# A change to a kernel

A Trainium2 kernel in raw Bass. Each change is traced through the code before it is run; then its result is given, and at the end why.

## The inputs

From the reference program:

~~~python
D_MODEL = 1024
BATCH = 1
SEQ = 1024
DEPTH = 1
DEC_BATCH = 8
DEC_SEQ = 1
PAST_LEN = 8192
PAGE_SIZE = 128
E_CONV = D_MODEL
E_POOL = D_MODEL
CONV_WIDTH = 31
CONV_BUF = CONV_WIDTH - 1
POOL_WINDOWS = (2, 4, 8, 16)
N_POOL_GROUPS = len(POOL_WINDOWS)
POOL_GROUP = E_POOL // N_POOL_GROUPS
POOL_BUF = max(POOL_WINDOWS) - 1
N_BRANCH = 2
D_IN = 3 * E_CONV + 2 * E_POOL + N_BRANCH * D_MODEL
RMS_EPS = 1e-6
LN_EPS = 1e-5
kernel_name = "conv_pool_gated_hybrid_step"
_drawn_inputs = setup_inputs
def setup_inputs(seed: int = 0) -> dict:
    key = jax.random.key(seed)
    ks = jax.random.split(key, 24)
    f32 = jnp.float32
    nrm = lambda k, s, sc: jax.random.normal(k, s, f32) * sc
    return {
        "x_prompt": nrm(ks[0], (BATCH, SEQ, D_MODEL), 1.0),
        "x_sample": nrm(ks[1], (DEC_BATCH, DEC_SEQ, D_MODEL), 1.0),
        "state_conv": nrm(ks[2], (DEPTH, DEC_BATCH, CONV_BUF, E_CONV), 1.0),
        "state_pool": nrm(ks[3], (DEPTH, DEC_BATCH, POOL_BUF, E_POOL), 1.0),
        "c_prompt": nrm(ks[4], (BATCH, D_MODEL), 1.0),
        "c_sample": nrm(ks[5], (DEC_BATCH, D_MODEL), 1.0),
        "w_ada": nrm(ks[6], (DEPTH, D_MODEL, 3 * D_MODEL), 0.5 * D_MODEL ** -0.5),
        "b_ada": nrm(ks[7], (DEPTH, 3 * D_MODEL), 0.01),
        "g_norm": 1.0 + nrm(ks[8], (DEPTH, D_MODEL), 0.02),
        "w_in": nrm(ks[9], (DEPTH, D_MODEL, D_IN), D_MODEL ** -0.5),
        "w_dw": nrm(ks[10], (DEPTH, CONV_WIDTH, E_CONV), CONV_WIDTH ** -0.5),
        "b_dw": nrm(ks[11], (DEPTH, E_CONV), 0.01),
        "ln_g": 1.0 + nrm(ks[12], (DEPTH, E_CONV), 0.02),
        "ln_b": nrm(ks[13], (DEPTH, E_CONV), 0.01),
        "w_a_out": nrm(ks[14], (DEPTH, E_CONV, D_MODEL), E_CONV ** -0.5),
        "w_grp": nrm(ks[15], (DEPTH, N_POOL_GROUPS, POOL_GROUP, POOL_GROUP), POOL_GROUP ** -0.5),
        "pool_scale": 1.0 + nrm(ks[16], (DEPTH, E_POOL), 0.1),
        "w_b_out": nrm(ks[17], (DEPTH, E_POOL, D_MODEL), E_POOL ** -0.5),
        "w_out": nrm(ks[18], (DEPTH, D_MODEL, D_MODEL), D_MODEL ** -0.5),
        "g_final": 1.0 + nrm(ks[19], (D_MODEL,), 0.02),
    }
def setup_inputs(seed=0):
    import zlib
    import numpy as np
    out = dict(_drawn_inputs(seed))
    spreads = {}
    factors = {'b_ada': 4.135,
     'g_norm': 2.839,
     'b_dw': 8.0,
     'ln_g': 8.0,
     'ln_b': 8.0,
     'pool_scale': 5.896,
     'g_final': 2.836}
    for name, (base, spread) in spreads.items():
        noise = np.random.default_rng([zlib.crc32(name.encode()), seed]).standard_normal(out[name].shape)
        drawn = base * np.exp(spread * noise) if base else spread * noise
        out[name] = __import__('jax').numpy.asarray(drawn.astype(out[name].dtype))
    for name, factor in factors.items():
        out[name] = (out[name] * factor).astype(out[name].dtype)
    return out
~~~

## The kernel

This version passes the check below. Parts that the changes do not touch are left out, as marked.

~~~python
from contextlib import ExitStack
import concourse.bass as bass
from concourse import mybir
F32 = mybir.dt.float32
F32R = mybir.dt.float32r
ACT = mybir.ActivationFunctionType
ALU = mybir.AluOpType
AX_X = mybir.AxisListType.X
P = 128
D = 1024
SEQ = 1024
NSAMP = 8
TOK = SEQ + NSAMP
CHUNKS = 3
CW = TOK // CHUNKS
KT = D // P
# ... lines 17 to 19 left out
POOL_MAX = 16
POOL_BUF = POOL_MAX - 1
DOUBLINGS = 4
NMOD = 1 + NSAMP
ADA_CHUNK = 512
ADA_BLOCKS = ADA_CHUNK // P
QUAD = 32
QUADS = P // QUAD
QCOLS = TOK // QUADS
TOKBS = 4
TOKB = CW // TOKBS
RMS_EPS = 1e-6
LN_EPS = 1e-5
HALF = TOK // 2
HALVES = (slice(0, HALF), slice(HALF, TOK))
QW = HALF // 2
KH = KT // 2
FORM_COLS = KH * P
FIRST_JOBS = [("glu_gate", 0), ("glu_gate", 1), ("glu_value", 0), ("glu_value", 1)]
JOB_B = len(FIRST_JOBS)
JOB_A = JOB_B + KT
JOB_OUT = JOB_A + KT
JOBS = JOB_OUT + KT
PAIR_ORDER = [
# ... lines 44 to 50 left out
N = len(PAIR_ORDER)
PAIR_OF = {pair: n for n, pair in enumerate(PAIR_ORDER)}
MIX_IN = {3: (0, 0), 4: (0, 1), 9: (1, 0), 10: (1, 1), 16: (2, 0), 17: (2, 1), 23: (3, 0), 24: (3, 1)}
# ... lines 54 to 59 stand in the diff
def item_table():
    items = [(form, 0) for form in ("P1", "P5", "P6", "P2", "P7")]
    for n in range(1, N):
# ... lines 63 to 65 left out
        else:
            items += [("P5", n), ("P2", n)]
    return items + [("P4", N - 1), ("P3", N - 1)]
# ... lines 69 to 74 stand in the diff
def act_output_table():
    done = {}
    for q, (form, n) in enumerate(ITEMS):
# ... lines 78 to 91 left out
        slot = AT["P3", PAIR_OF["pool_in", g]] + 2
# ... lines 93 to 112 left out
    form, n = ITEMS[slot - 1] if slot else ("", 0)
# ... lines 114 to 116 left out
    if form in ("P5", "P3"):
# ... lines 118 to 121 left out
    if slot in POOL_STEPS:
# ... lines 123 to 126 left out
    for slot in reversed(range(LAST)):
        lag[slot] = min(LAG, lag[slot + 1] + SLOT_COST - slot_cost(slot + 1))
    return lag
def tap_table():
    taps = {slot: [] for slot in range(LAST + 1)}
    lag = lag_table()
    clock, late, left, g, last_x = 0, 0, {0: 0, 1: 0}, -1, 1
    for slot in range(LAST + 1):
        clock = max(clock, late + slot * SLOT_COST) + slot_cost(slot)
        if slot in TAPS_FROM["P3"]:
            g += 1
            left[0] = CONV_W - 1
        if slot in TAPS_FROM["P4"]:
            left[1] = CONV_W - 1
        due = g + 1 < PAIRS and slot == AT["P5", PAIR_OF["glu_value", g + 1]]
        while left[0] + left[1]:
# ... lines 143 to 149 left out
            last_x = x
# ... lines 151 to 153 left out
    while left[0] + left[1]:
# ... lines 155 to 157 left out
        last_x = x
    late_taps = taps[LAST - 1][1:] + taps[LAST]
    taps[LAST - 1], taps[LAST] = taps[LAST - 1][:1], []
    return taps, late_taps + rest
TAPS, REST_TAPS = tap_table()
# ... lines 163 to 169 stand in the diff
POOL_STORE_AT = later("P3", "pool_in", 10)
# ... lines 171 to 179 left out
SUMS_0_AT = 5
SUMS_1_AT = 6
SPREAD_AT = 3
OUT_PARTS = [(0, 0, 4), (0, 4, KT), (1, 0, 4), (1, 4, KT), (2, 0, 2), (2, 2, 4), (2, 4, 6), (2, 6, KT)]
B_HI = [0, 1, 2, 3, 8, 9, 10, 11]
B_LO = [4, 5, 6, 7, 12, 13, 14, 15]
N_PAR = CONV_W + 2
N_POOLC = DOUBLINGS + 1 + 2 * POOL_MAX
def lo_count(s):
    return 2 + s + 1 if s < JOB_B else s + 1
def raw_count(s):
    return 16 * (s // 2 + 1) if s < JOB_B else 16 * (s // 2)
def build(nc, t):
    with ExitStack() as ctx:
        base = (nc.sbuf_base + 31) // 32 * 32
        def at(name, shape, dt, offset):
            return nc.alloc_sbuf_tensor_at(name, [P] + shape, dt, offset=offset)
        ROW = TOK * 4
        zone_h = base
        zone_g = zone_h + 2 * KT * ROW
        zone_b = zone_g + 2 * KT * ROW
        zone_rest = zone_b + KT * ROW + 448
        hr = at("hr", [2 * KT, TOK], F32R, zone_h)
        hf = at("hf", [2 * KT, TOK], F32, zone_h)
        gr = at("gr", [2 * KT, TOK], F32R, zone_g)
        gf = at("gf", [2 * KT, TOK], F32, zone_g)
        bf = at("bf", [KT, TOK], F32, zone_b)
# ... lines 207 to 211 left out
        def place(name, shape, dt):
            size = 4
            for n in shape:
                size *= n
            o = cursor[0]
            cursor[0] += (size + 31) // 32 * 32
            return at(name, shape, dt, o)
# ... lines 219 to 226 left out
        w_raw = place("w_raw", [2, KT * P], F32)
        raw_at = zone_rest
        raw4 = at("raw4", [4, FORM_COLS], F32, raw_at)
# ... lines 230 to 232 left out
        w_hi = at("w_hi", [2, KT * P], F32R, pool_at)
        w_lo = at("w_lo", [2, KT * P], F32R, pool_at + 2 * KT * P * 4)
        row_mean = place("row_mean", [TOK], F32)
        stage_lo = place("stage_lo", [2, TOK], F32)
        stage_hi = place("stage_hi", [2, TOK], F32)
        pool_s1 = place("pool_s1", [POOL_MAX + SEQ], F32)
# ... lines 239 to 249 left out
        eye = place("eye", [P], F32)
        tok_rstd = place("tok_rstd", [CHUNKS * TOKBS], F32)
# ... lines 252 to 261 stand in the diff
        row_rstd = stage_hi[:, 1, :]
        full_a = stage_hi[:, 1, :]
        G_NORM, LN_G, LN_B, G_FINAL = range(4)
        ps8 = ctx.enter_context(nc.psum_tensor("ps8", [P, 8, 512], F32))
# ... lines 266 to 269 left out
        def bank_a(n):
            return ps8[:, n % 2 * 2:n % 2 * 2 + 2, 0:QW]
        bank_b = ps8[:, 4:6, 0:QW]
        bank_c = ps8[:, 6:8, 0:QW]
        def halves(ap):
            return ap.rearrange("p (c t) -> p c t", c=2)
        def row_of(n, x):
# ... lines 277 to 279 left out
            if kind == "glu_value":
                return conv_u[:, x, CONV_BUF:CONV_BUF + TOK]
# ... lines 282 to 288 stand in the diff
                return w_hi[:, s, cols_], w_lo[:, s, cols_]
            if q < 2:
                cols_ = slice(q * FORM_COLS, (q + 1) * FORM_COLS)
                return w_hi[:, 0, cols_], w_lo[:, 0, cols_]
            return hr[:, q % 4, HALF:HALF + FORM_COLS], hr[:, KT + q % 4, HALF:HALF + FORM_COLS]
# ... lines 294 to 300 left out
        def cols(c):
            return slice(c * CW, (c + 1) * CW)
        def sem(name):
            return ctx.enter_context(nc.semaphore(name))
# ... lines 305 to 310 left out
        raw_full = [sem("raw_full0"), sem("raw_full1")]
        first_half_loaded = [sem("first_half_loaded0"), sem("first_half_loaded1")]
        raw_loaded = [sem(f"raw_loaded{i}") for i in range(4)]
# ... lines 314 to 317 left out
        y_loaded = [sem(f"y_loaded{i}") for i in range(4)]
# ... lines 319 to 324 stand in the diff
        pool_state_stored = sem("pool_state_stored")
# ... lines 326 to 345 left out
        t_summed = sem("t_summed")
        t_hi_done = sem("t_hi_done")
        t_lo_done = sem("t_lo_done")
# ... lines 349 to 351 left out
        gate_ready = sem("gate_ready")
        w_hi_done = sem("w_hi_done")
        w_lo_done = sem("w_lo_done")
        pe_done = sem("pe_done")
# ... lines 356 to 358 left out
        sum_added = [sem("sum_added0"), sem("sum_added1")]
        item_hi = sem("item_hi")
        item_lo = sem("item_lo")
        item_done = sem("item_done")
        seeded = sem("seeded")
        u2_ready = sem("u2_ready")
        u3_ready = sem("u3_ready")
        c11_out = sem("c11_out")
        c12_out = sem("c12_out")
        c21_out = sem("c21_out")
        c22_out = sem("c22_out")
# ... lines 370 to 375 left out
        dve_evac = sem("dve_evac")
# ... lines 377 to 398 left out
        m_lo_done = sem("m_lo_done")
# ... lines 400 to 405 stand in the diff
        f_spread = sem("f_spread")
# ... lines 407 to 411 left out
        def _(sp):
# ... lines 413 to 506 left out
            def load_main(s):
                if s < JOB_B + 4:
                    sp.wait_ge(item_lo, LAST + 4)
                else:
                    sp.wait_ge(w_lo_done, lo_count(s - 2))
                sp.dma_start(w_raw[:, s % 2, :], t["w_main"][MAIN_B + s - JOB_B]).then_inc(raw_full[s % 2], 16)
# ... lines 513 to 537 left out
            sp.wait_ge(pe_done, JOB_A)
# ... lines 539 to 541 left out
            sp.dma_start(gf[:, KT + 2:2 * KT, :], t["sig_a"][:, 2:KT]).then_inc(siga_loaded[1], 16)
            load_main(JOB_A + 3)
# ... lines 544 to 557 stand in the diff
            sp.wait_ge(out_stored, 16 * len(OUT_PARTS))
# ... lines 559 to 565 stand in the diff
            return t["w_sums"][2 * c:2 * c + 2, n].rearrange("a p c -> p a c")
        @block.gpsimd
        def _(pool):
# ... lines 569 to 573 left out
            def add_row(r):
                pool.wait_ge(y_free, 16 * (r // 2 + 1))
                if r:
                    pool.wait_ge(mean_added, 16 * r)
                pool.dma_start(row_mean[:], t["y_conv"][:, r, :], accum_op=ALU.add).then_inc(mean_added, 16)
            def sum_phase(c, k):
# ... lines 580 to 598 left out
                if k == 3:
                    pool.wait_ge(copied, copies + 16)
                    pool.dma_start(s2, a11, accum_op=ALU.add).then_inc(added, 16)
# ... lines 602 to 604 left out
                if k == 5:
# ... lines 606 to 621 stand in the diff
                quad = slice(k % QUADS * QUAD, (k % QUADS + 1) * QUAD)
                return nc.tensor.matmul(bank[quad, :], c_act[:, k, :], w[:, k, :], start=(k < QUADS), stop=(k >= KT - QUADS),
                                        tile_position=(0, k % QUADS * QUAD))
            def modulation_turn(bank, rows):
                for j in range(ADA_BLOCKS):
                    last = nc.tensor.matmul(bank[:, j * NMOD:(j + 1) * NMOD], rows[:, j * P:(j + 1) * P], pick[:], start=True, stop=True)
# ... lines 628 to 726 left out
            def block_product(q, bank, x_hi, x_lo, n_k=KH, start=False):
                wh, wl = ring(q)
                for k in range(n_k):
                    w_cols = slice(k * P, (k + 1) * P)
                    for c in range(2):
                        t_cols = slice(c * QW, (c + 1) * QW)
                        nc.tensor.matmul(bank[:, c, :], wh[:, w_cols], x_hi[:, k, t_cols], start=start and k == 0, stop=False,
                                         skip_group_check=True)
                        nc.tensor.matmul(bank[:, c, :], wh[:, w_cols], x_lo[:, k, t_cols], start=False, stop=False,
                                         skip_group_check=True)
                    for c in range(2):
                        t_cols = slice(c * QW, (c + 1) * QW)
                        last = nc.tensor.matmul(bank[:, c, :], wl[:, w_cols], x_hi[:, k, t_cols], start=False, stop=(k == n_k - 1),
                                                skip_group_check=True)
                return last
# ... lines 742 to 813 left out
            def job_pairs(first, count, hi, lo):
                for s in range(first, first + count):
                    pe.wait_ge(w_lo_done, lo_count(s))
                    pe.wait_ge(dve_evac, s - 1 - JOB_B)
                    job(s % 2, hi, lo)
# ... lines 819 to 845 left out
            def single(s, hi, lo, before_k=None):
                pe.wait_ge(w_lo_done, lo_count(s))
                pe.wait_ge(dve_evac, s - 1 - JOB_B)
                job(s % 2, hi, lo, before_k=before_k)
            def gate_chunk(n):
                pe.wait_ge(gate_loaded, 16 * (n + 1))
                for k in range(KT):
                    last = modulation_product(aux[:, n, :], k, gate_raw)
# ... lines 854 to 865 left out
            single(JOB_A + 5, a_hi, a_lo)
# ... lines 867 to 874 stand in the diff
                        t0 = c * CW + b * TOKB
                        last = nc.tensor.matmul(aux[0:TOKB, c % 2, b:b + 1], row[:, t0:t0 + TOKB], ones[:, 0:1],
                                                start=(n == 0), stop=(n == len(rows) - 1))
                last.then_inc(f_var_done, 1)
            def spread(c):
                pe.wait_ge(f_inverse_ready, c)
                for b in range(TOKBS):
                    column = tok_rstd[0:TOKB, c * TOKBS + b:c * TOKBS + b + 1]
                    last = nc.tensor.matmul(aux[:, c % 2, b * TOKB:(b + 1) * TOKB], column.broadcast_to([TOKB, P]),
# ... lines 884 to 915 stand in the diff
            def split_hi(slot, n, loaded):
                act.wait_ge(raw_full[slot], loaded)
                nc.scalar.activation(w_hi[:, slot, 0:n], w_raw[:, slot, 0:n], ACT.Copy).then_inc(w_hi_done, 1)
# ... lines 919 to 983 left out
            def item_split(q):
                n = item_columns(q)
                if q < 2:
                    act.wait_ge(pe_done, 3)
                elif q < 6:
# ... lines 989 to 998 stand in the diff
                evac_first(s)
            for form in ("P6", "P7", "P5", "P4"):
                act.wait_ge(t_summed, 3 if form == "P6" else 4)
                nc.scalar.activation(tr[:, T_OF[form], 0], tf[:, T_OF[form], 1], ACT.Copy).then_inc(t_hi_done, 1)
# ... lines 1003 to 1037 left out
            for slot in range(1, LAST + 1):
# ... lines 1039 to 1077 left out
                if slot in POOL_HI_AT:
                    g, x = POOL_HI_AT[slot]
                    act.wait_ge(p_ready, 2 * g + x + 1)
# ... lines 1081 to 1087 stand in the diff
                    act.dma_start(sum_output(c, 2), a21).then_inc(sum_first[(c - 2) % 6], 16)
                if slot == LAST - 2:
# ... lines 1090 to 1094 left out
            c12_function(N - 1)
            store_tile(N - 1, 0)
# ... lines 1097 to 1103 stand in the diff
            for c in range(CHUNKS):
                act.wait_ge(mean_done, c + 1)
                nc.scalar.activation(row_mean[:, cols(c)], aux[:, c % 2, 0:CW], ACT.Copy).then_inc(mean_ready, 1)
            for e in range(KT):
# ... lines 1108 to 1110 left out
                nc.scalar.activation(hf[:, e, :], bf[:, e, :], ACT.Square).then_inc(y_squared, 1)
# ... lines 1112 to 1130 left out
            for m in range(KT):
                if m in (3, 4):
                    n = m - 3
                    act.wait_ge(gate_done, n + 1)
                    nc.scalar.activation(gate_rows[:], aux[:, n, :], ACT.Copy).then_inc(gate_rows_ready, 1)
# ... lines 1136 to 1153 stand in the diff
                else:
# ... lines 1155 to 1157 left out
        def _(dve):
            v = nc.vector
            links = [0]
            def link(ins):
                links[0] += 1
                ins.then_inc(dve_chain, 1)
                dve.wait_ge(dve_chain, links[0])
# ... lines 1165 to 1245 left out
            def first_value(x):
                s = 2 + x
                dve.wait_ge(pe_done, s + 1)
                dve.wait_ge(act_evac, x + 1)
                v.tensor_tensor(by_chunk(conv_u[:, x, CONV_BUF:CONV_BUF + TOK]), ps_job(s), by_chunk(stage_hi[:, x, :]), ALU.mult).then_inc(glu_evac, 1)
                dve.wait_ge(glu_evac, x + 1)
                state_column("glu_value", 0, x)
            def item_lo_part(q):
# ... lines 1254 to 1260 stand in the diff
                    dve.wait_ge(conv_state_stored, 32 * g)
# ... lines 1262 to 1266 left out
                if kind in STORED and n != STORES[0]:
                    dve.wait_ge(stage_free[2 + x], 16 * STORES.index(n))
            def results(slot):
                form, n = ITEMS[slot - 1]
                kind, g = PAIR_ORDER[n]
                first, second = HALVES
# ... lines 1273 to 1413 left out
                b_split_lo(e)
# ... lines 1415 to 1421 stand in the diff
                dve.wait_ge(pe_done, s + 1)
                dve.wait_ge(sigb_loaded[m // 2], 16)
                row = hf[:, KT + m, :]
                v.tensor_tensor(by_chunk(row), ps_job(s), by_chunk(row), ALU.mult).then_inc(dve_evac, 1)
# ... lines 1426 to 1462 left out
            for m in range(KT):
# ... lines 1464 to 1472 left out
                v.tensor_tensor(gr[:, KT + m, :], m_row, gr[:, m, :].bitcast(F32), ALU.subtract).then_inc(m_lo_done, 1)
                if m in (4, 5):
                    n = m - 4
                    dve.wait_ge(gate_turned, n + 1)
                    v.tensor_tensor(mod[:, 4 + n, :, :], aux[:, n, 0:ADA_BLOCKS * NMOD].rearrange("p (j n) -> p j n", j=ADA_BLOCKS),
                                    wide(ada_b[:, 4 + n, :], NMOD), ALU.add).then_inc(gate_ready, 1)
            def new_x(m, c0, c1):
                gate = mod[:, 4 + m // 4, m % 4, :]
# ... lines 1481 to 1512 stand in the diff
                dve.wait_ge(f_std_ready, c + 1)
# ... lines 1514 to 1516 left out
            def norm(rstd):
                c, m0, m1 = next(parts)
# ... lines 1519 to 1541 stand in the diff
            for _ in range(4):
                norm(aux[:, 0, 0:CW])
def kernel(**inputs):
# ... lines 1545 to 1595 left out
    for k, shape in outs.items():
# ... lines 1597 to 1603 stand in the diff
        return x.transpose(2, 1, 0).reshape(x.shape[2], D)
# ... lines 1605 to 1610 left out
~~~

## The check

Each version is built for the chip and then run in the instruction-level simulator with its race detector on. The run must end, and the outputs must be finite and agree with the reference within bounds. A version can fail by a data race, a semaphore race, a deadlock, NaN or inf, wrong values, a read of memory that it has not written, or a refusal by the build. The simulator fills memory that was never written with NaN and refuses most reads of bytes that still belong to an earlier tile.

## Change 1, to the kernel above

~~~diff
--- before.py
+++ after.py
@@ -54,6 +54,13 @@
 FIRST_PAIR_BLOCK = len(FIRST_JOBS)
 MAIN_B = FIRST_PAIR_BLOCK + 2 * N
 MIX_WIDTH = 2 * P
+SUM_CHUNKS = N // 2 + 1
+OUT_A, OUT_B = N, N + 1
+OUT_TILE = {OUT_A: 2, OUT_B: 4}
+OUT_ITEMS = [("P1", OUT_A), ("P1", OUT_B), ("P6", OUT_A), ("P2", OUT_A), ("P7", OUT_A), ("P5", OUT_A), ("P4", OUT_A), ("P3", OUT_A),
+             ("P6", OUT_B), ("P2", OUT_B), ("P7", OUT_B), ("P5", OUT_B), ("P4", OUT_B), ("P3", OUT_B)]
+OUT_AT = {item: i for i, item in enumerate(OUT_ITEMS)}
+FIRST_STRASSEN = JOB_OUT + 2
 STORED = {"conv_z": "silu_z", "merge_a": "sig_a", "merge_b": "sig_b"}
 STORES = [n for n, (kind, _) in enumerate(PAIR_ORDER) if kind in STORED]
 W_IN_PART = {"glu_value": 0, "glu_gate": 1, "conv_z": 2, "pool_in": 3, "pool_z": 4, "merge_a": 5, "merge_b": 6}
@@ -69,6 +76,9 @@
 ITEMS = item_table()
 LAST = len(ITEMS)
 AT = {item: q for q, item in enumerate(ITEMS)}
+OUT_LAST = LAST + len(OUT_ITEMS)
+OUT_SPLIT = LAST + 4
+OUT_T_LO = ["P6", "P7", "P5", "P4"]
 SUM_OF = {"P5": 0, "P6": 1, "P7": 2, "P3": 3}
 SUMS_ADDED = {"P5": 32, "P7": 32, "P6": 48, "P3": 64}
 T_OF = {"P6": 0, "P7": 1, "P5": 2, "P4": 3}
@@ -163,7 +173,7 @@
 Y_STORE_AT = {max(slot for slot in TAPS if (g, 0) in TAPS[slot] or (g, 1) in TAPS[slot]) + 7: g for g in range(PAIRS - 1)}
 def later(form, kind, slots):
     return {(AT[form, PAIR_OF[kind, g]] if (kind, g) in PAIR_OF else 0) + slots: g for g in range(PAIRS)}
-MEAN_AT = {3 * 9 + 1: 0, 3 * 9 + 2: 1, 3 * 12 + 1: 2, 3 * 12 + 2: 3}
+MEAN_AT = {3 * 9 + 1: 0, 3 * 9 + 2: 1, 3 * 12 + 1: 2, 3 * 12 + 2: 3, 3 * 13 + 1: 4, 3 * 13 + 2: 5}
 TAP0_AT = {GV_AT[form][g] + 2: (g, x) for g in range(PAIRS) for x, form in enumerate(("P3", "P4")) if (g, x) != (0, 0)}
 CONV_STORE_AT = later("P3", "glu_value", 9)
 CONV_EXT_AT = later("P4", "glu_value", 14)
@@ -252,10 +262,15 @@
         mod = place("mod", [6, ADA_BLOCKS, NMOD], F32)
         ones = place("ones", [P], F32)
         eps = place("eps", [3], F32)
+        minus_gate = place("minus_gate", [2, ADA_BLOCKS], F32)
         assert cursor[0] <= nc.sbuf_usable_end, (cursor[0], nc.sbuf_usable_end)
         ada_rows = at("ada_rows", [2, ADA_CHUNK], F32, zone_h + (2 * KT - 2) * ROW)
         gate_raw = at("gate_raw", [KT, ADA_CHUNK], F32, zone_g + 4 * ROW)
         gate_rows = at("gate_rows", [ADA_CHUNK], F32, ext_at)
+        out_tr = [at("out_tr_h", [2, 2, KH, HALF], F32R, zone_h), at("out_tr_b", [2, 2, KH, HALF], F32R, zone_b)]
+        out_tf = [at("out_tf_h", [2, 2, KH, HALF], F32, zone_h), at("out_tf_b", [2, 2, KH, HALF], F32, zone_b)]
+        u2_out, u3_out = row_mean[:, 0:HALF], row_mean[:, HALF:TOK]
+        sq_tile = pool_s1[:, 0:TOK]
         stage = [stage_lo[:, 0, :], stage_lo[:, 1, :], stage_hi[:, 0, :], stage_hi[:, 1, :]]
         sq_sum = stage_hi[:, 0, :]
         x_rstd = stage_hi[:, 0, 0:QCOLS]
@@ -282,7 +297,22 @@
             if kind == "pool_in":
                 return pool_u[:, x, POOL_MAX:POOL_MAX + TOK]
             return stage_lo[:, x, :] if kind == "pool_z" else stage_hi[:, x, :]
+        def out_t(form, part, full=False):
+            j = T_OF[form]
+            return (out_tf if full else out_tr)[j // 2][:, j % 2, part]
+        def x_res(m):
+            return stage_lo[:, m % 2, :] if m < KT - 2 else hf[:, m - (KT - 2), :]
+        def raw_slot(q):
+            return (q - OUT_SPLIT) % 4 if q >= OUT_SPLIT else q % 4
+        def raw_landed(q):
+            if q < OUT_SPLIT:
+                return 16 * (q // 4 + 1)
+            return 16 * (len(range(raw_slot(q), OUT_SPLIT, 4)) + (q - OUT_SPLIT) // 4 + 1)
         def ring(q):
+            if q >= OUT_SPLIT:
+                s, half = raw_slot(q) // 2, raw_slot(q) % 2
+                cols_ = slice(half * FORM_COLS, (half + 1) * FORM_COLS)
+                return w_hi[:, s, cols_], w_lo[:, s, cols_]
             if q >= LAST:
                 s, half = (q - LAST) % 2, (q - LAST) // 2
                 cols_ = slice(half * FORM_COLS, (half + 1) * FORM_COLS)
@@ -319,6 +349,7 @@
         siluz_loaded = sem("siluz_loaded")
         siga_loaded = [sem("siga_loaded0"), sem("siga_loaded1")]
         xres_loaded = [sem("xres_loaded0"), sem("xres_loaded1")]
+        xlast_loaded = [sem("xlast_loaded0"), sem("xlast_loaded1")]
         stage_free = [sem(f"stage_free{i}") for i in range(4)]
         y_free = sem("y_free")
         conv_state_stored = sem("conv_state_stored")
@@ -400,6 +431,7 @@
         x_new_ready = sem("x_new_ready")
         x_new_squared = sem("x_new_squared")
         x_new_summed = sem("x_new_summed")
+        x_new_added = sem("x_new_added")
         f_var_done = sem("f_var_done")
         f_std_ready = sem("f_std_ready")
         f_inverse_ready = sem("f_inverse_ready")
@@ -544,14 +576,50 @@
             load_main(JOB_A + 4)
             sp.wait_ge(gate_done, 1)
             sp.dma_start(gate_raw[:], t["w_ada"][5]).then_inc(gate_loaded, 16)
-            for s in range(JOB_A + 5, JOB_OUT + 3):
+            for s in range(JOB_A + 5, FIRST_STRASSEN):
                 load_main(s)
-            sp.wait_ge(pe_done, JOB_OUT)
-            sp.dma_start(hf[:, 0:2, :], t["x_t"][:, 0:2]).then_inc(xres_loaded[0], 16)
-            load_main(JOB_OUT + 3)
-            sp.dma_start(hf[:, 2:KT, :], t["x_t"][:, 2:KT]).then_inc(xres_loaded[1], 16)
-            for s in range(JOB_OUT + 4, JOBS):
-                load_main(s)
+            def load_x(m):
+                landed = xres_loaded if m < KT - 2 else xlast_loaded
+                sp.dma_start(x_res(m), t["x_t"][:, m]).then_inc(landed[m % 2], 16)
+            def load_out_item(i):
+                form, n = OUT_ITEMS[i]
+                if i < 4:
+                    sp.wait_ge(w_lo_done, lo_count(JOB_OUT + i // 2))
+                else:
+                    sp.wait_ge(item_lo, OUT_SPLIT + i - 3)
+                tile = MAIN_B + 2 * KT + OUT_TILE[n]
+                q = OUT_SPLIT + i
+                if form == "P1":
+                    source = t["w_main"][tile][:, lower]
+                elif form == "P2":
+                    source = t["w_main"][tile][:, upper]
+                elif form == "P4":
+                    source = t["w_main"][tile + 1][:, upper]
+                else:
+                    sp.wait_ge(sum_added[n // 2 % 2], 64 * (n // 4) + SUMS_ADDED[form])
+                    source = t["w_sums"][n, SUM_OF[form]]
+                sp.dma_start(raw4[:, raw_slot(q), :], source).then_inc(raw_loaded[raw_slot(q)], 16)
+            load_x(0)
+            load_x(1)
+            for i in range(4):
+                load_out_item(i)
+            sp.wait_ge(x_new_ready, 1)
+            load_x(2)
+            sp.wait_ge(x_new_ready, 2)
+            load_x(3)
+            for i in range(4, len(OUT_ITEMS)):
+                load_out_item(i)
+            sp.wait_ge(x_new_ready, 3)
+            load_x(5)
+            sp.wait_ge(x_new_ready, 4)
+            load_x(4)
+            sp.wait_ge(item_lo, OUT_SPLIT + 12)
+            sp.dma_start(w_raw[:, 1, :], t["w_main"][MAIN_B + JOBS - 1 - JOB_B]).then_inc(raw_full[1], 16)
+            sp.wait_ge(item_done, LAST + OUT_AT["P6", OUT_B] + 1)
+            load_x(6)
+            load_x(7)
+            sp.wait_ge(item_lo, OUT_SPLIT + 14)
+            sp.dma_start(w_raw[:, 0, :], t["w_main"][MAIN_B + JOBS - 2 - JOB_B]).then_inc(raw_full[0], 16)
             for n, (c, m0, m1) in enumerate(OUT_PARTS):
                 sp.wait_ge(y_out_ready, n + 1)
                 sp.dma_start(t["y"][:, m0:m1, cols(c)], hf[:, KT + m0:KT + m1, cols(c)]).then_inc(out_stored, 16)
@@ -559,7 +627,7 @@
             sp.wait_ge(conv_state_stored, 32 * PAIRS)
             sp.wait_ge(pool_state_stored, 32 * PAIRS)
         def sum_inputs(c):
-            first = FIRST_PAIR_BLOCK + 4 * c
+            first = FIRST_PAIR_BLOCK + 4 * c if c < N // 2 else MAIN_B + 2 * KT + OUT_TILE[OUT_A]
             tiles0, tiles1 = (t["w_main"][first + x:first + 4:2].rearrange("a p c -> p a c") for x in range(2))
             return tiles0[:, :, 0:FORM_COLS], tiles0[:, :, FORM_COLS:], tiles1[:, :, 0:FORM_COLS], tiles1[:, :, FORM_COLS:]
         def sum_output(c, n):
@@ -606,16 +674,14 @@
                     pool.wait_ge(copied, copies + 32)
                     pool.dma_start(s4, a12, accum_op=ALU.add).then_inc(added, 16)
             pool.wait_ge(ada_loaded[3][1], 16)
-            for step in range(3 * (N // 2) + 3):
+            for step in range(3 * SUM_CHUNKS + 3):
                 c, k = step // 3, step % 3
                 if c >= 1:
                     sum_phase(c - 1, 3 + k)
-                if c < N // 2:
+                if c < SUM_CHUNKS:
                     sum_phase(c, k)
                 if step in MEAN_AT:
                     add_row(MEAN_AT[step])
-            for r in range(4, 6):
-                add_row(r)
         @block.tensor
         def _(pe):
             def modulation_product(bank, k, w):
@@ -867,8 +933,34 @@
             job_pairs(JOB_A + 6, 2, a_hi, a_lo)
             m_hi, m_lo = [gr[:, k, :] for k in range(KT)], [gr[:, KT + k, :] for k in range(KT)]
             single(JOB_OUT, m_hi, m_lo, before_k=lambda k: pe.wait_ge(m_lo_done, k + 1))
-            job_pairs(JOB_OUT + 1, 4, m_hi, m_lo)
-            single(JOB_OUT + 5, m_hi, m_lo)
+            single(JOB_OUT + 1, m_hi, m_lo)
+            def out_t_product(i, bank, form, n, start=False):
+                if n == OUT_A:
+                    pe.wait_ge(t_lo_done, 4 + OUT_T_LO.index(form) + 1)
+                block_product(OUT_SPLIT + i, bank, out_t(form, 0), out_t(form, 1), start=start).then_inc(item_done, 1)
+            for i, (form, n) in enumerate(OUT_ITEMS):
+                pe.wait_ge(item_lo, OUT_SPLIT + i + 1)
+                if form == "P1":
+                    pe.wait_ge(dve_evac, FIRST_STRASSEN - 1 + (n - OUT_A) - JOB_B)
+                    block_product(OUT_SPLIT + i, bank_a(n), gr[:, 0:KH, HALVES[0]], gr[:, KT:KT + KH, HALVES[0]], start=True).then_inc(item_done, 1)
+                if form == "P2":
+                    pe.wait_ge(seeded, n + 1)
+                    block_product(OUT_SPLIT + i, bank_b, gr[:, KH:KT, HALVES[0]], gr[:, KT + KH:2 * KT, HALVES[0]]).then_inc(item_done, 1)
+                if form == "P3":
+                    pe.wait_ge(c22_out, n + 1)
+                    block_product(OUT_SPLIT + i, bank_c, gr[:, KH:KT, HALVES[1]], gr[:, KT + KH:2 * KT, HALVES[1]]).then_inc(item_done, 1)
+                if form == "P6":
+                    pe.wait_ge(seeded, n + 1)
+                    out_t_product(i, bank_a(n), form, n)
+                if form == "P7":
+                    pe.wait_ge(u2_ready, n + 1)
+                    out_t_product(i, bank_a(n), form, n)
+                if form == "P4":
+                    pe.wait_ge(u3_ready, n + 1)
+                    out_t_product(i, bank_a(n), form, n)
+                if form == "P5":
+                    pe.wait_ge(c12_out, n)
+                    out_t_product(i, bank_c, form, n, start=True)
             def token_columns(c, rows):
                 for b in range(TOKBS):
                     for n, row in enumerate(rows):
@@ -884,32 +976,36 @@
                                             eye[0:TOKB, 0:TOKB], start=True, stop=True)
                 last.then_inc(f_spread, 1)
             def last_product(c, s, after_k={}):
-                if c == 0:
-                    pe.wait_ge(w_lo_done, lo_count(s))
-                    pe.wait_ge(dve_evac, s - 1 - JOB_B)
                 for k in range(KT):
+                    if c == 0 and s == JOBS - 1 and k == 0:
+                        pe.wait_ge(w_lo_done, lo_count(FIRST_STRASSEN))
+                        pe.wait_ge(c21_out, OUT_B + 1)
+                        pe.wait_ge(c11_out, OUT_B + 1)
+                    if c == 0 and s == JOBS - 2 and k in (0, KH):
+                        pe.wait_ge(w_lo_done, lo_count(FIRST_STRASSEN + 1 + k // KH))
                     last = k_step(s % 2, k, slice(k * P, (k + 1) * P), m_hi[k], m_lo[k], KT, chunks=[c])
                     if k in after_k:
                         after_k[k]()
                 last.then_inc(pe_done, 1)
             def sums_0():
+                pe.wait_ge(c12_out, OUT_B + 1)
                 pe.wait_ge(x_new_summed, 1)
                 token_sums(aux[:, 0, 0:CW], sq_sum[:, cols(0)], f_var_done)
             def sums_1():
                 pe.wait_ge(x_new_summed, 2)
                 token_columns(1, [sq_sum])
+            last_product(0, JOBS - 1)
             last_product(0, JOBS - 2)
-            last_product(0, JOBS - 1)
-            last_product(1, JOBS - 2, {SUMS_0_AT: sums_0})
-            last_product(1, JOBS - 1)
-            last_product(2, JOBS - 2, {SUMS_1_AT: sums_1})
-            last_product(2, JOBS - 1, {SPREAD_AT: lambda: spread(1)})
+            last_product(1, JOBS - 1, {SUMS_0_AT: sums_0})
+            last_product(1, JOBS - 2)
+            last_product(2, JOBS - 1, {SUMS_1_AT: sums_1})
+            last_product(2, JOBS - 2, {SPREAD_AT: lambda: spread(1)})
             pe.wait_ge(x_new_ready, KT)
             keep_warm(WARM_FINAL)
             pe.wait_ge(f_std_ready, 1)
             pe.wait_ge(x_new_summed, 3)
             pe.wait_ge(x_new_squared, KT - 2 + 2 * CHUNKS)
-            token_columns(2, [sq_sum, bf[:, KT - 1, :]])
+            token_columns(2, [sq_sum, bf[:, KT - 2, :]])
             spread(2)
         @block.scalar
         def _(act):
@@ -989,10 +1085,14 @@
                     act.wait_ge(pe_done, 4)
                 elif q < LAST:
                     act.wait_ge(item_done, q - 3)
+                elif q < OUT_SPLIT:
+                    act.wait_ge(item_done, AT["MIX", max(MIX_IN)] + 1)
+                elif q < OUT_SPLIT + 4:
+                    act.wait_ge(pe_done, JOB_OUT + (q - OUT_SPLIT) // 2 + 1)
                 else:
-                    act.wait_ge(item_done, AT["MIX", max(MIX_IN)] + 1)
-                act.wait_ge(raw_loaded[q % 4], 16 * (q // 4 + 1))
-                nc.scalar.activation(ring(q)[0][:, 0:n], raw4[:, q % 4, 0:n], ACT.Copy).then_inc(item_hi, 1)
+                    act.wait_ge(item_done, LAST + q - OUT_SPLIT - 3)
+                act.wait_ge(raw_loaded[raw_slot(q)], raw_landed(q))
+                nc.scalar.activation(ring(q)[0][:, 0:n], raw4[:, raw_slot(q), 0:n], ACT.Copy).then_inc(item_hi, 1)
             for s in range(2):
                 act.wait_ge(pe_done, s + 1)
                 split_hi(s, KT * P, raw_count(s + 2))
@@ -1081,7 +1181,7 @@
                     nc.scalar.activation(pool_p[:, x, :], sig[:, x, :], ACT.Copy).then_inc(p_hi_done, 1)
                 if slot in TAP0_AT:
                     tap0(*TAP0_AT[slot])
-                if form == "P1" and n % 2 == 0 and n // 2 + 2 < N // 2:
+                if form == "P1" and n % 2 == 0 and n // 2 + 2 < SUM_CHUNKS:
                     c = n // 2 + 2
                     a21 = sum_inputs(c)[2]
                     act.dma_start(sum_output(c, 0), a21).then_inc(sum_first[(c - 2) % 6], 16)
@@ -1097,7 +1197,7 @@
             for e in range(3, KT):
                 b_split_hi(e)
             def split_for(s):
-                if s + 2 < JOBS:
+                if s + 2 < FIRST_STRASSEN:
                     act.wait_ge(pe_done, s + 1)
                     split_hi(s % 2, KT * P, raw_count(s + 2))
             split_for(JOB_B)
@@ -1136,18 +1236,72 @@
                 split_for(JOB_A + m)
                 act.wait_ge(m_full, m + 1)
                 nc.scalar.activation(gr[:, m, :], hf[:, KT + m, :], ACT.Copy).then_inc(m_hi_done, 1)
-            def final_square(n, m, t0, t1):
+            def final_square(n, m, t0, t1, square):
                 row = hf[:, KT + m, t0:t1]
                 act.wait_ge(x_new_ready, n + 1)
-                nc.scalar.activation(bf[:, m, t0:t1], row, ACT.Square).then_inc(x_new_squared, 1)
+                nc.scalar.activation(square, row, ACT.Square).then_inc(x_new_squared, 1)
                 act.wait_ge(x_new_squared, n + 1)
                 nc.scalar.activation(row, row, ACT.Copy, scale=vecs[:, G_FINAL, m:m + 1]).then_inc(x_new_scaled, 1)
-            for m in range(KT - 2):
-                split_for(JOB_OUT + m)
-                final_square(m, m, 0, TOK)
+            def tile_square(n, m):
+                if n >= 2:
+                    act.wait_ge(x_new_added, n - 1)
+                final_square(n, m, 0, TOK, sq_tile if n else sq_sum)
+            def out_t_hi(form, count):
+                act.wait_ge(t_summed, 4 + count)
+                nc.scalar.activation(out_t(form, 0), out_t(form, 1, full=True), ACT.Copy).then_inc(t_hi_done, 1)
+            def out_seed(n):
+                act.wait_ge(item_done, LAST + OUT_AT["P1", n] + 1)
+                if n == OUT_A:
+                    act.wait_ge(dve_evac, FIRST_STRASSEN - JOB_B)
+                else:
+                    act.wait_ge(c11_out, n)
+                nc.scalar.activation(bank_b, bank_a(n), ACT.Copy).then_inc(seeded, 1)
+            def last_hi(slot, n, items):
+                act.wait_ge(item_done, LAST + items)
+                act.wait_ge(raw_full[slot], raw_count(FIRST_STRASSEN + slot))
+                nc.scalar.activation(w_hi[:, slot, n], w_raw[:, slot, n], ACT.Copy).then_inc(w_hi_done, 1)
+            out_t_hi("P5", 1)
+            out_t_hi("P7", 2)
+            item_split(OUT_SPLIT)
+            item_split(OUT_SPLIT + 1)
+            out_t_hi("P6", 3)
+            out_t_hi("P4", 4)
+            tile_square(0, 0)
+            item_split(OUT_SPLIT + 2)
+            item_split(OUT_SPLIT + 3)
+            out_seed(OUT_A)
+            tile_square(1, 1)
+            for i, (form, n) in enumerate(OUT_ITEMS):
+                act.wait_ge(item_done, LAST + i + 1)
+                if form == "P6":
+                    if n == OUT_B:
+                        act.wait_ge(c12_out, n)
+                    nc.scalar.activation(halves(u2_out), bank_a(n), ACT.Copy).then_inc(u2_ready, 1)
+                if form == "P7":
+                    if n == OUT_B:
+                        act.wait_ge(c22_out, n)
+                    nc.scalar.activation(halves(u3_out), bank_a(n), ACT.Copy).then_inc(u3_ready, 1)
+                if (form, n) == ("P2", OUT_A):
+                    out_seed(OUT_B)
+                if i + 4 < len(OUT_ITEMS):
+                    item_split(OUT_SPLIT + i + 4)
+                if (form, n) == ("P3", OUT_A):
+                    tile_square(2, 3)
+                if (form, n) == ("P2", OUT_B):
+                    tile_square(3, 2)
+                if (form, n) == ("P5", OUT_B):
+                    last_hi(1, slice(0, KT * P), 12)
+                if (form, n) == ("P4", OUT_B):
+                    last_hi(0, slice(0, FORM_COLS), 13)
+                if (form, n) == ("P3", OUT_B):
+                    last_hi(0, slice(FORM_COLS, KT * P), 14)
+            tile_square(4, 5)
+            tile_square(5, 4)
             for c in range(CHUNKS):
                 for j in range(2):
-                    final_square(KT - 2 + 2 * c + j, KT - 2 + j, c * CW, (c + 1) * CW)
+                    m = KT - 1 - j
+                    t0, t1 = c * CW, (c + 1) * CW
+                    final_square(KT - 2 + 2 * c + j, m, t0, t1, bf[:, m, t0:t1])
                 act.wait_ge(f_var_done, c + 1)
                 if c == 0:
                     nc.scalar.activation(row_rstd[:, cols(c)], aux[:, 0, 0:CW], ACT.Sqrt, bias=eps[:, 0:1]).then_inc(f_std_ready, 1)
@@ -1254,7 +1408,7 @@
                 n = item_columns(q)
                 dve.wait_ge(item_hi, q + 1)
                 hi, lo = ring(q)
-                v.tensor_tensor(lo[:, 0:n], raw4[:, q % 4, 0:n], hi[:, 0:n].bitcast(F32), ALU.subtract).then_inc(item_lo, 1)
+                v.tensor_tensor(lo[:, 0:n], raw4[:, raw_slot(q), 0:n], hi[:, 0:n].bitcast(F32), ALU.subtract).then_inc(item_lo, 1)
             def row_free(n, x):
                 kind, g = PAIR_ORDER[n]
                 if kind == "glu_value" and g:
@@ -1415,7 +1569,7 @@
             row_add(0)
             row_add(1)
             def split_for(s):
-                if s + 2 < JOBS:
+                if s + 2 < FIRST_STRASSEN:
                     split_lo(s % 2, KT * P, lo_count(s + 2))
             def merge_b(m):
                 s = JOB_B + m
@@ -1481,32 +1635,116 @@
                 for c in range(c0, c1):
                     w = min(CW, SEQ - c * CW)
                     last = v.scalar_tensor_tensor(out=hf[:, KT + m, c * CW:c * CW + w], in0=ps[:, (JOB_OUT + m) % 2, c, 0:w],
-                                                  scalar=gate[:, 0:1], in1=hf[:, m, c * CW:c * CW + w], op0=ALU.mult, op1=ALU.add)
+                                                  scalar=gate[:, 0:1], in1=x_res(m)[:, c * CW:c * CW + w], op0=ALU.mult, op1=ALU.add)
                 if c1 == CHUNKS:
                     xs = hf[:, KT + m, SEQ:TOK]
                     link(v.tensor_tensor(xs, ps[:, (JOB_OUT + m) % 2, CHUNKS - 1, CW - NSAMP:CW], gate[:, 1:NMOD], ALU.mult))
-                    last = v.tensor_tensor(xs, xs, hf[:, m, SEQ:TOK], ALU.add)
+                    last = v.tensor_tensor(xs, xs, x_res(m)[:, SEQ:TOK], ALU.add)
                 return last
-            dve.wait_ge(gate_ready, 2)
-            for m in range(KT - 2):
+            def out_t_lo(form, count):
+                dve.wait_ge(t_hi_done, 4 + count)
+                v.tensor_tensor(out_t(form, 1), out_t(form, 1, full=True), out_t(form, 0).bitcast(F32), ALU.subtract).then_inc(t_lo_done, 1)
+            def plain_x(m):
                 dve.wait_ge(pe_done, JOB_OUT + m + 1)
-                dve.wait_ge(xres_loaded[min(m // 2, 1)], 16)
+                dve.wait_ge(xres_loaded[m], 16)
                 link(new_x(m, 0, CHUNKS))
                 dve.sem_inc(dve_evac, 1)
                 dve.sem_inc(x_new_ready, 1)
-                split_for(JOB_OUT + m)
-                if m >= 1:
-                    dve.wait_ge(x_new_squared, m + 1)
-                    link(v.tensor_tensor(sq_sum, bf[:, 0, :] if m == 1 else sq_sum, bf[:, m, :], ALU.add))
-            def last_x(c, m):
-                n = 2 * c + m - (KT - 2)
-                dve.wait_ge(pe_done, JOBS - 2 + n + 1)
+            def add_square(n):
+                dve.wait_ge(x_new_squared, n + 1)
+                link(v.tensor_tensor(sq_sum, sq_sum, sq_tile, ALU.add))
+                dve.sem_inc(x_new_added, 1)
+            def second_half(m):
+                gate = mod[:, 4 + m // 4, m % 4, :]
+                xp, xs = (hf[:, KT + m, cols_] for cols_ in (slice(HALF, SEQ), slice(SEQ, TOK)))
+                v.scalar_tensor_tensor(out=xp, in0=xp, scalar=gate[:, 0:1], in1=x_res(m)[:, HALF:SEQ], op0=ALU.mult, op1=ALU.add)
+                link(v.tensor_tensor(xs, xs, gate[:, 1:NMOD], ALU.mult))
+                link(v.tensor_tensor(xs, xs, x_res(m)[:, SEQ:TOK], ALU.add))
+            def out_result(i):
+                form, n = OUT_ITEMS[i]
+                m = OUT_TILE[n]
+                landed = 16 * (m // 2 + 1)
+                first, second = HALVES
+                if form not in ("P2", "P5", "P4", "P3"):
+                    return
+                dve.wait_ge(item_done, LAST + i + 1)
+                if form == "P2":
+                    dve.wait_ge(xres_loaded[0], landed)
+                    v.scalar_tensor_tensor(out=halves(hf[:, KT + m, first]), in0=bank_b, scalar=mod[:, 4 + m // 4, m % 4, 0:1],
+                                           in1=halves(x_res(m)[:, first]), op0=ALU.mult, op1=ALU.add).then_inc(c11_out, 1)
+                if form == "P5":
+                    dve.wait_ge(u3_ready, n + 1)
+                    v.scalar_tensor_tensor(out=halves(hf[:, KT + m + 1, second]), in0=bank_c, scalar=-1.0, in1=halves(u3_out),
+                                           op0=ALU.mult, op1=ALU.subtract).then_inc(c22_out, 1)
+                    dve.wait_ge(c22_out, n + 1)
+                    dve.wait_ge(xres_loaded[1], landed)
+                    second_half(m + 1)
+                if form == "P4":
+                    link(v.scalar_tensor_tensor(out=halves(hf[:, KT + m + 1, first]), in0=bank_a(n),
+                                                scalar=minus_gate[:, (m + 1) // 4, (m + 1) % 4:(m + 1) % 4 + 1],
+                                                in1=halves(x_res(m + 1)[:, first]), op0=ALU.mult, op1=ALU.add))
+                    dve.sem_inc(c21_out, 1)
+                    dve.sem_inc(x_new_ready, 1)
+                if form == "P3":
+                    dve.wait_ge(u2_ready, n + 1)
+                    v.tensor_tensor(halves(hf[:, KT + m, second]), bank_c, halves(u2_out), ALU.add).then_inc(c12_out, 1)
+                    dve.wait_ge(c12_out, n + 1)
+                    second_half(m)
+                    dve.sem_inc(x_new_ready, 1)
+            def last_lo(slot, n, count):
+                dve.wait_ge(w_hi_done, count)
+                v.tensor_tensor(w_lo[:, slot, n], w_raw[:, slot, n], w_hi[:, slot, n].bitcast(F32), ALU.subtract).then_inc(w_lo_done, 1)
+            ot1, ot2, ot3, ot4 = (out_t(form, 1, full=True) for form in ("P5", "P6", "P7", "P4"))
+            m_rows = hf[:, KT:2 * KT, :]
+            link(v.tensor_tensor(ot1, m_rows[:, 0:KH, HALVES[0]], m_rows[:, 0:KH, HALVES[1]], ALU.subtract))
+            dve.sem_inc(t_summed, 1)
+            link(v.tensor_tensor(ot3, m_rows[:, KH:KT, HALVES[1]], m_rows[:, 0:KH, HALVES[1]], ALU.subtract))
+            dve.sem_inc(t_summed, 1)
+            dve.wait_ge(gate_ready, 2)
+            v.tensor_scalar(minus_gate[:], mod[:, 4:6, :, 0], -1.0, None, ALU.mult)
+            plain_x(0)
+            item_lo_part(OUT_SPLIT)
+            item_lo_part(OUT_SPLIT + 1)
+            link(v.scalar_tensor_tensor(out=ot2, in0=ot1, scalar=-1.0, in1=m_rows[:, KH:KT, HALVES[1]], op0=ALU.mult, op1=ALU.subtract))
+            dve.sem_inc(t_summed, 1)
+            link(v.scalar_tensor_tensor(out=ot4, in0=ot2, scalar=-1.0, in1=m_rows[:, KH:KT, HALVES[0]], op0=ALU.mult, op1=ALU.subtract))
+            dve.sem_inc(t_summed, 1)
+            out_t_lo("P6", 3)
+            plain_x(1)
+            item_lo_part(OUT_SPLIT + 2)
+            item_lo_part(OUT_SPLIT + 3)
+            out_t_lo("P7", 2)
+            out_t_lo("P5", 1)
+            add_square(1)
+            for i in range(len(OUT_ITEMS)):
+                out_result(i)
+                if i + 4 < len(OUT_ITEMS):
+                    item_lo_part(OUT_SPLIT + i + 4)
+                if i == 0:
+                    out_t_lo("P4", 4)
+                if OUT_ITEMS[i] == ("P6", OUT_B):
+                    add_square(2)
+                if OUT_ITEMS[i] == ("P7", OUT_B):
+                    add_square(3)
+                if OUT_ITEMS[i] == ("P5", OUT_B):
+                    last_lo(1, slice(0, KT * P), lo_count(FIRST_STRASSEN))
+                if OUT_ITEMS[i] == ("P4", OUT_B):
+                    last_lo(0, slice(0, FORM_COLS), lo_count(FIRST_STRASSEN + 1))
+                if OUT_ITEMS[i] == ("P3", OUT_B):
+                    last_lo(0, slice(FORM_COLS, KT * P), lo_count(FIRST_STRASSEN + 2))
+            add_square(4)
+            add_square(5)
+            def last_x(c, j):
+                n = 2 * c + j
+                m = KT - 1 - j
+                dve.wait_ge(pe_done, FIRST_STRASSEN + n + 1)
+                dve.wait_ge(xlast_loaded[m % 2], 16)
                 new_x(m, c, c + 1).then_inc(x_new_ready, 1)
             def last_sum(c, tiles):
-                for m in tiles:
-                    dve.wait_ge(x_new_squared, 2 * c + m + 1)
-                    ins = v.tensor_tensor(sq_sum[:, cols(c)], sq_sum[:, cols(c)], bf[:, m, cols(c)], ALU.add)
-                    if m != tiles[-1]:
+                for j in tiles:
+                    dve.wait_ge(x_new_squared, KT - 2 + 2 * c + j + 1)
+                    ins = v.tensor_tensor(sq_sum[:, cols(c)], sq_sum[:, cols(c)], bf[:, KT - 1 - j, cols(c)], ALU.add)
+                    if j != tiles[-1]:
                         link(ins)
                 ins.then_inc(x_new_summed, 1)
             def inverse(c):
@@ -1519,23 +1757,23 @@
                 dve.wait_ge(x_new_scaled, KT + 2 * c)
                 rows = hf[:, KT + m0:KT + m1, cols(c)]
                 v.tensor_tensor(rows, rows, rstd.unsqueeze(1).broadcast_to([P, m1 - m0, CW]), ALU.mult).then_inc(y_out_ready, 1)
-            last_two = [KT - 2, KT - 1]
-            last_x(0, KT - 2)
-            last_x(0, KT - 1)
+            last_two = [0, 1]
+            last_x(0, 0)
+            last_x(0, 1)
             last_sum(0, last_two)
             dve.wait_ge(f_std_ready, 1)
             link(v.reciprocal(row_rstd[:, cols(0)], row_rstd[:, cols(0)]))
-            last_x(1, KT - 2)
+            last_x(1, 0)
             norm(row_rstd[:, cols(0)])
-            last_x(1, KT - 1)
+            last_x(1, 1)
             last_sum(1, last_two)
             norm(row_rstd[:, cols(0)])
-            last_x(2, KT - 2)
+            last_x(2, 0)
             inverse(1)
-            last_sum(2, [KT - 2])
+            last_sum(2, [0])
             dve.wait_ge(f_spread, 1)
             norm(aux[:, 1, 0:CW])
-            last_x(2, KT - 1)
+            last_x(2, 1)
             norm(aux[:, 1, 0:CW])
             inverse(2)
             dve.wait_ge(f_spread, 2)
@@ -1597,7 +1835,7 @@
         t[k] = nc.dram_tensor(k, shape, F32, kind="ExternalOutput").ap()
     for k in ("y_conv", "sig_a", "sig_b", "silu_z", "b"):
         t[k] = nc.dram_tensor(k, [P, KT, TOK], F32, kind="Internal").ap()
-    t["w_sums"] = nc.dram_tensor("w_sums", [N, 4, P, FORM_COLS], F32, kind="Internal").ap()
+    t["w_sums"] = nc.dram_tensor("w_sums", [N + 2, 4, P, FORM_COLS], F32, kind="Internal").ap()
     build(nc, t)
     r = run_bass_kernel_spmd(nc, [sent], core_ids=[0]).results[0]
     def rows(x):
~~~

### Trace

1. Hunks in order.
 - Constants: SUM_CHUNKS, OUT_A/OUT_B = N, N+1, 14 OUT_ITEMS, FIRST_STRASSEN = 22, OUT_SPLIT, MEAN_AT moved.
 - SBUF: `minus_gate`, `out_tr`/`out_tf` over zone_h and zone_b, `u2_out`/`u3_out` in row_mean, `sq_tile` in pool_s1, x rows in stage_lo.
 - Helpers `x_res`, `raw_slot`, `raw_landed`, `ring`. Semaphores `xlast_loaded`, `x_new_added`.
 - SP: new load order. Pool: one more sum chunk, add_row 4 and 5 inside the loop.
 - PE: items replace jobs 22 to 25, and the last two tiles swap. ACT and DVE: matching splits, seeds, results and squares.
 - DRAM: `w_sums` grows to N+2.

2. Numbers. JOB_B=4, JOB_A=12, JOB_OUT=20, JOBS=28. Seven kinds of four pairs less the two first pairs give N=26, so MAIN_B=56. OUT_A=26 and OUT_B=27. `sum_inputs(13)` starts at 56+16+2=74, so tiles 74,76 and 75,77. P1/P2 of OUT_A use tile 74, and P4 uses 75. Chunk 13 writes w_sums 26 and 27, inside 28 rows. SP waits `sum_added[13 % 2]` at 64*6+SUMS_ADDED; chunk 13 is the seventh odd chunk. Matches.

3. Is the algebra right? ot1=B11-B12, ot3=B22-B12, ot2=B12-B11-B22, ot4=B11-B12+B22-B21. With a21 and a22 unsigned and sums by addition only, Winograd on the negated lower rows gives P5=(a21+a22)ot1, P6=(a11+a21+a22)ot2, P7=(a11+a21)ot3, P3=(all)B22. Then C12=U2+P5+P3, C22=-(P5+U3), C21=-(U3+P4). The code has `bank_c + u2_out`, `scalar=-1.0 ... subtract u3_out`, and `minus_gate` times bank_a. Signs agree, given that the unprinted parts of `sum_phase` add in that way, as SUMS_ADDED 32/48/32/64 suggests.

4. Do the T tiles overwrite live data? One zone tile is 2*2*4*516*4 = 33024 bytes, exactly eight rows of 4128. The job-A operands lie outside the printed lines; DVE passed the wait for the last A job in the merge loop before ot1, so any PE read there is over. `plain_x(0)` writes hf row 8, and plain_x(1) row 9; ot1 and ot3 read rows 8 to 11 earlier, while ot2 and ot4 read only rows 12 to 15. Rows 12 and 13 (tiles 4, 5) are written much later. No overlap in time.

5. Split order. t_summed reaches 5,6,7,8 for P5,P7,P6,P4; `out_t_hi` waits exactly those. `t_hi_done` follows the same order. DVE lows come P6,P7,P5,P4, equal to OUT_T_LO. ot2 reads full ot1 and ot4 reads full ot2 before either is replaced, each behind a `link`.

6. Weight slots. raw_slot 0,1 is w_raw[0] and 2,3 is w_raw[1]. Items 0,1 wait `w_lo_done` 21 (job 20 split), items 2,3 wait 22. ring reuse waits pe_done 21 and 22. Item 4 waits item_lo OUT_SPLIT+1 and item_done LAST+1. Item 13 waits item_lo OUT_SPLIT+10 and item_done LAST+10. Slots 2,3 last hold items 10,11, and `wait_ge(item_lo, OUT_SPLIT + 12)` precedes the w_raw[1] load; items 12,13 need 14, which is waited. `raw_landed` counts earlier uses of the slot plus one.

7. Last weights. After job 21, w_lo_done is 22. last_lo yields 23, 24, 25. PE waits lo_count(22)=23 for job 27, then 24 and 25 at k=0 and 4 of job 26. raw_full for both slots is 16*11 after loads of jobs 23-equivalent and 22-equivalent; the previous load of each was the tenth. Exact.

8. PSUM. bank_a(26)=0,1, bank_a(27)=2,3, bank_b=4,5, bank_c=6,7. The definition of ps and aux is left out; three banks per job slot and aux in 6,7 is the layout the waits presume. P1 A needs evac 17 (job 20). P1 B, which may touch job 21's banks, needs 18. The seed into bank_b also needs 18. P6 waits seeded, P7 waits u2_ready, P4 waits u3_ready, P3 waits c22_out, so each accumulation starts after the read of its bank. The Trainium skill's PSUM page reports an error when two engines touch one bank and quadrant together. ACT's second seed waits `c11_out` 27, after DVE's read. Job 27 waits c21_out and c11_out at 28, freeing 2,3,4,5. `sums_0` waits c12_out 28 before aux. No concurrent pair appears.

9. Does bank_c meet an unread gate result? P5 waits t_lo_done, which DVE raises after `dve.wait_ge(gate_ready, 2)`; that read of aux is finished.

10. u2_out for OUT_B waits c12_out 27, u3_out waits c22_out 27; both are the final reads for OUT_A. The first u2 write follows P6, which follows DVE's T work after all merges.

11. Residual loads. xres_loaded[0] takes x0,x2,x4 and [1] takes x1,x3,x5; `landed` is 32 and 48. x_new_ready 3 is P4 A (tile 3), so load_x(5) replaces a dead row; 4 is P3 A (tile 2), so load_x(4) too. x6 and x7 land in hf rows 0,1, which are P6's part 0; SP waits for P6 B. They do not touch P7's rows 4 to 7.

12. Deadlock by SP order? load_x(4) stands after item 13's load, which needs item 9's low part, produced at DVE trip 5. DVE needs x4 only at trip 9. ACT: P6 B waits c12_out from DVE trip 7, and DVE trip 7 needs item 11's high part, issued in ACT trip 7. Closed.

13. Squares. add_square(1..4) gives x_new_added 1..4; tile_square(2..5) wait 1..4. DVE adds 2 after trip 8, ACT squares tile 3 after trip 7. ACT's tile_square(3,2) at trip 9 needs count 2, and DVE's add_square(3) sits at trip 10. The loop advances. Sq_tile is 1032 of pool_s1's 1040 words.

14. Tail. x_new_ready is 6 before last_x. pe_done becomes 23 for job 27 chunk 0, matching `FIRST_STRASSEN + n + 1`. Squares into bf rows 6,7 overlie P4's part 1, read last by P4 B, before job 27. token_columns takes bf[:, KT-2], the j=1 tile that last_sum(2,[0]) omits. Norm waits x_new_scaled 8+2c, correct.

15. Pool: add_row(4) now runs at step 40, between phases of chunk 12, and waits y_free 48. It would hang only if the third conv store came after items needing chunk 12's last sums (pairs 24, 25). `due` forces group 2's taps out around glu_value 3, with the store seven slots on. PAIR_ORDER is left out; from the printed lines no cycle follows.

16. New operands: minus_gate [P,2,4], written before many linked DVE instructions and read as [P,1]; gates and x rows are SBUF, with one PSUM input per instruction. It adds 32 bytes; the total cannot be formed. Earlier readers of stage_lo are in omitted lines, and load_x(0) follows load_main(21), which waits for job 19's low part.

17. Weighing: no fault was found. The riskiest new access is load_x(0) into stage_lo with no wait of its own; it is covered by `sp.wait_ge(w_lo_done, lo_count(s - 2))` at s=21, and the pool row wait comes next. The forecast is that the version passes.

Verdict before the run: it passes the check (chance of passing: 77 in 100).

### Result

The version passed the check. It also gave the right result on a Trainium2 chip.

## Why change 1 passed

A near version failed with a semaphore race:

~~~text
SemaphoreRace: DVE (I-12010) waits for semaphore $143 xres_loaded0 >= 48, which can be met by SP (I-793) (incremented it to 48) and also by SP (I-797) (incremented it to 64): on hardware the wait may pass after either.
~~~

From that version to this one:

~~~diff
--- before.py
+++ after.py
@@ -350,4 +350,5 @@
         siga_loaded = [sem("siga_loaded0"), sem("siga_loaded1")]
         xres_loaded = [sem("xres_loaded0"), sem("xres_loaded1")]
+        xlast_loaded = [sem("xlast_loaded0"), sem("xlast_loaded1")]
         stage_free = [sem(f"stage_free{i}") for i in range(4)]
         y_free = sem("y_free")
@@ -579,5 +580,6 @@
                 load_main(s)
             def load_x(m):
-                sp.dma_start(x_res(m), t["x_t"][:, m]).then_inc(xres_loaded[m % 2], 16)
+                landed = xres_loaded if m < KT - 2 else xlast_loaded
+                sp.dma_start(x_res(m), t["x_t"][:, m]).then_inc(landed[m % 2], 16)
             def load_out_item(i):
                 form, n = OUT_ITEMS[i]
@@ -1737,5 +1739,5 @@
                 m = KT - 1 - j
                 dve.wait_ge(pe_done, FIRST_STRASSEN + n + 1)
-                dve.wait_ge(xres_loaded[m % 2], 64)
+                dve.wait_ge(xlast_loaded[m % 2], 16)
                 new_x(m, c, c + 1).then_inc(x_new_ready, 1)
             def last_sum(c, tiles):
~~~

The easiest place to break was the shared residual counters. A `wait_ge` accepts any later increment, so for the DMA loads on these counters an increment that the wait does not count must be ordered after the wait or after the increments that it counts. The message reports a breach of this rule.

`xres_loaded[0]` now receives only x0, x2 and x4, reaching 16, 32 and 48. Before x2 is issued, SP waits `x_new_ready` 1, after DVE has passed 16. Before x4 it waits `x_new_ready` 4, which the first P3 raises after the first P2's wait for 32. `xres_loaded[1]` is guarded likewise: SP waits 2 before x3 and 3 before x5. Each load is thus issued only after the previous value was consumed.

In the near version x6 also went to `xres_loaded[0]`, taking it to 64. SP issued x6 after item 8 (P6 of OUT_B) was done, but DVE waits for 48 at item 9 (P2 of OUT_B). Nothing orders x6's increment after that wait, nor after x4's increment. That is the message's pair: in the printed code only x4's load takes this counter to 48 and only x6's takes it to 64. The DMA skill page explains the chip hazard: increments from two DMAs in flight can mix.

`landed = xres_loaded if m < KT - 2 else xlast_loaded` sends x6 and x7 to two counters with one load each, and `last_x` waits 16 on them.

The trace in hindsight. The forecast was right. Step 11 came closest: it listed x0, x2, x4 and x1, x3, x5, the values 32 and 48, and the `x_new_ready` gates of x4 and x5, but used them for row reuse. It never asked whether a later increment could meet the wait for 48, nor why x6 and x7 have `xlast_loaded`. Step 17 called load_x(0) the riskiest access instead.

One clause of step 17 does not hold: it says that "the pool row wait comes next", but after `load_x(0)` and `load_x(1)` the next wait in SP is `load_out_item`'s wait on `w_lo_done`, and no wait on a pool row is printed there. Step 3 rested on the unseen `sum_phase`, step 8 on an unseen bank layout, step 15 on the unseen `PAIR_ORDER`, and step 16 on unseen readers of `stage_lo`. The check found no fault at any of these; the chip run also gave the right result.

To carry over. When a change puts more DMA loads on an existing counter, check for each wait value that the next increment is issued only after that wait has passed, or after the increments that the wait counts have arrived. Where it is neither, as with x6 here, such a wait before that load or its own semaphore cures it.
